# A change to a kernel

A Trainium2 kernel in Tile. Each change is traced through the code before it is run; then its result is given, and at the end why.

## The inputs

From the reference program:

~~~python
D_MODEL = 1024
BATCH = 1
SEQ = 128
DEPTH = 1
DEC_BATCH = 1
DEC_SEQ = 128
PAST_LEN = 128
GRID_W = 64
D_INNER = 2 * D_MODEL
HEAD_DIM = 64
N_HEADS = D_INNER // HEAD_DIM
N_GROUPS = 8
HEADS_PER_GROUP = N_HEADS // N_GROUPS
D_STATE = 128
SSM_CONV = 5
CHUNK = 128
D_XBC = D_INNER + 2 * N_GROUPS * D_STATE
D_CONF = D_MODEL
CONF_KERNEL = 31
N_EXPERTS = 32
TOP_K = 4
D_EXPERT = D_MODEL
SWIGLU_LIMIT = 7.0
SWIGLU_ALPHA = 1.702
D_IN_PROJ = D_INNER + D_XBC + 2 * N_HEADS + 2 * D_CONF + 2 * D_MODEL
EPS = 1e-6
kernel_name = "hybrid_ssd_conformer_moe_diffusion_step"
~~~

The reference program's inputs, by name, type and shape:

~~~text
x_prompt: float32 [1, 128, 1024]
x_sample: float32 [1, 128, 1024]
state_ssm: float32 [1, 1, 2, 32, 64, 128]
c: float32 [1, 1024]
c_ctx: float32 [1024]
w_ada: float32 [1, 1024, 6144]
b_ada: float32 [1, 6144]
norm_mix: float32 [1, 1024]
norm_ffn: float32 [1, 1024]
w_in: float32 [1, 1024, 10304]
ssm_conv_w: float32 [1, 5, 4096]
ssm_conv_b: float32 [1, 4096]
dt_bias: float32 [1, 2, 32]
a_log: float32 [1, 2, 32]
d_skip: float32 [1, 32]
ssm_norm_w: float32 [1, 2048]
w_ssd_out: float32 [1, 2048, 1024]
conf_dw_w: float32 [1, 31, 1024]
conf_dw_b: float32 [1, 1024]
conf_ln_w: float32 [1, 1024]
conf_ln_b: float32 [1, 1024]
w_conf_out: float32 [1, 1024, 1024]
b_conf_out: float32 [1, 1024]
b_gate: float32 [1, 2048]
w_o: float32 [1, 1024, 1024]
w_router: float32 [1, 1024, 32]
b_router: float32 [1, 32]
w_gu: float32 [1, 32, 1024, 2048]
b_gu: float32 [1, 32, 2048]
w_down: float32 [1, 32, 1024, 1024]
b_down: float32 [1, 32, 1024]
norm_final: float32 [1024]
~~~

## The kernel

This version passes the check below. Parts that the changes do not touch are left out, as marked.

~~~python
from contextlib import ExitStack
import numpy as np
import concourse.bass as bass
import concourse.tile as tile
from concourse import mybir
from concourse._compat import with_exitstack
F32 = mybir.dt.float32
F32R = mybir.dt.float32r
BF16 = mybir.dt.bfloat16
I32 = mybir.dt.int32
U32 = mybir.dt.uint32
AF = mybir.ActivationFunctionType
ALU = mybir.AluOpType
PSUM = bass.MemoryType.PSUM
ET = mybir.EngineType
ALL = [ET.PE, ET.DVE, ET.Activation, ET.Pool, ET.SP]
P = 128
D = 1024
KC = D // P
T = 256
NG = 8
NE = 32
TOPK = 4
CAP = 64
# ... lines 25 to 32 left out
REGS = 8
# ... lines 34 to 51 left out
NOUT = 144
@with_exitstack
def hybrid_step(ctx, tc, A):
    nc = tc.nc
    V, S, G, PE = nc.vector, nc.scalar, nc.gpsimd, nc.tensor
    con = ctx.enter_context(tc.tile_pool(name="con", bufs=1))
# ... lines 58 to 60 left out
    mixer = ctx.enter_context(ExitStack())
    mc = mixer.enter_context(tc.tile_pool(name="mc", bufs=1))
    gpool = mixer.enter_context(tc.tile_pool(name="gpool", bufs=1))
    weights = mixer.enter_context(ExitStack())
# ... lines 65 to 67 left out
    phase = weights.enter_context(ExitStack())
# ... lines 69 to 71 left out
    def bank(tag, name, bufs):
        return ps.tile([P, 512], F32, name=name, tag=tag, bufs=bufs)
    last_load = [None]
    def piece(pool, name, src, shape):
        t = pool.tile(shape, F32, name=name, tag="r")
        last_load[0] = nc.sync.dma_start(t, src)
        return t
    cT = s1.tile([P, KC, 2], F32, name="cT", tag="m40", bufs=2)
    nc.sync.dma_start(cT, A["c_pack"])
    xn = keep.tile([P, KC, T], F32, name="xn", tag="xn", bufs=1)
    S.dma_start(xn, A["x_pack"])
    prm = mc.tile([P, NPRM], F32, name="prm", tag="prm")
    S.dma_start(prm, A["prm"])
# ... lines 85 to 91 left out
    ada_w = A["w_ada"].rearrange("l (k p) n -> p (l k) n", p=P)
# ... lines 93 to 120 left out
    half = slice(0, 64), slice(64, P)
# ... lines 122 to 130 left out
    one = con.tile([P, 1], F32, name="one")
    V.memset(one, 1.0)
    b_gt = mc.tile([P, P], BF16, name="b_gt")
    V.tensor_scalar(b_gt, jp, 0.0, None, op0=ALU.is_gt)
    def fill(n, tag, bufs, after=None):
        t = bank(tag, f"fill{tag}{n}", bufs)
        with tc.issue_after(after.ins) if after else ExitStack():
            for _ in range(n):
                ins = PE.matmul(t.rearrange("p (a b) -> p a b", b=P), b_one, b_one.unsqueeze(1).to_broadcast([P, 4, P]),
                                start=True, stop=True, skip_group_check=True)
# ... lines 141 to 145 left out
    for i in range(4):
        r = slice(32 * i, 32 * i + 32)
# ... lines 148 to 155 left out
    def rstd_of(sums, scale, eps, name, n=2):
        v = wk.tile([P, n], F32, name=name + "v", tag="rv", bufs=2)
        V.tensor_scalar(v, sums, scale, eps, op0=ALU.mult, op1=ALU.add)
# ... lines 159 to 166 left out
    def col_sums(out, sq, k, last):
        for s in range(2):
            ins = PE.matmul(out[:, s:s + 1], sq[:, s * P:(s + 1) * P], one,
                            start=(k == 0 and s == 0), stop=last, skip_group_check=True)
        return ins
    th = s1.tile([P, KC, 2], F32, name="th", tag="m41", bufs=2)
    S.activation(th, cT, AF.Tanh, scale=0.5)
# ... lines 174 to 179 left out
    def ada_products(c, w, out, start, stop, r0=0):
        for r, part in enumerate(w, r0):
            for j in range(4):
                PE.matmul(out[32 * j:32 * j + 32, :], sc_[:, 4 * r + j, 6 - 2 * c:38 - 2 * c], part[:, j, :],
                          start=(start and r == 0), stop=(stop and r == 1), skip_group_check=True)
    def to_mod(rows, i, n, by):
        pc = bank("E", f"pc{i}", 1)
        for b in range(4):
            PE.matmul(pc[:, 2 * n * b:2 * n * (b + 1)], rows[:, b * P:(b + 1) * P], selp[:, 0:2 * n], start=True, stop=True)
        V.tensor_tensor(mod.rearrange("p (i b) s -> p i b s", b=4)[:, i:i + (n - 1) * by + 1:by],
                        pc[:, 0:8 * n].rearrange("p (b i s) -> p i b s", b=4, i=n),
                        col("b_ada", 0, 48).rearrange("p (i b) -> p i b", b=4)[:, i:i + (n - 1) * by + 1:by]
                        .unsqueeze(3).to_broadcast([P, n, 4, 2]), ALU.add)
    fill(20, "C", 2)
# ... lines 194 to 203 left out
    fill(8, "C", 2, bcast_rows(rb0, r0))
# ... lines 205 to 210 left out
    def modulate(h, pm, meanwhile=None):
# ... lines 212 to 216 left out
        ks = slice(4 * h, 4 * h + 4)
# ... lines 218 to 220 left out
        for k in range(4 * h, 4 * h + 4):
            for s in range(2):
                sl = slice(s * P, (s + 1) * P)
                (G if k % 4 == 2 else V).tensor_scalar(xn[:, k, sl], xn[:, k, sl], a1[:, k, s:s + 1], mod[:, k, s:s + 1], op0=ALU.mult, op1=ALU.add)
# ... lines 225 to 230 left out
    with tc.issue_after(last_load[0].ins):
        last_load[0] = nc.sync.dma_start(w_dt, A["w_dt"])
        nc.sync.dma_start(hcol, A["head_cols"])
# ... lines 234 to 238 left out
    def split(hi, lo, w, m, ks):
# ... lines 240 to 244 left out
        with tc.issue_after(last_act[0].ins) if m == P and ks.stop - ks.start < KC else ExitStack():
            S.copy(hi[:, ks, 0:m], w[:, ks])
        V.tensor_tensor(lo[:, ks, 0:m], w[:, ks], hi[:, ks, 0:m], ALU.subtract)
    def ahead(n):
        while len(staged) < n:
            w = next(blocks, None)
            if w is None:
                return
            m = w.shape[-1]
            pool = stg[nsplit[0] % len(stg)]
            hi = pool.tile([P, KC, P], F32R, name=f"wh{nsplit[0]}", tag="whi")
            lo = pool.tile([P, KC, P], F32R, name=f"wl{nsplit[0]}", tag="wlo")
            for ks in (slice(0, 4), slice(4, 8)) if nsplit[0] < NSPLIT else (slice(0, KC),):
                if ks.start:
                    late.append((hi, lo, w, m, ks))
                else:
                    split(hi, lo, w, m, ks)
            nsplit[0] += 1
            staged.append((hi, lo, m))
    def proj(out, hi_m, lo_m, first=True, last=True, late=False):
        ahead(1)
        hi, lo, n = staged.pop(0)
        ahead(AHEAD)
        order = [(w, m, k) for ks in ((range(KC - 2), range(KC - 2, KC)) if late else (range(KC),)) for w, m in ((hi, hi_m), (hi, lo_m), (lo, hi_m)) for k in ks]
        for i, (w, m, k) in enumerate(order):
            last_wo[0] = PE.matmul(out, w[:, k, 0:n], m[:, k, :], start=first and i == 0, stop=last and i == len(order) - 1,
                      skip_group_check=True)
    def proj_h(out):
        proj(out, hT[:, 0], hT[:, 1])
    def proj_halves(outs):
        ahead(len(outs))
        pm = bank("D", "pm1", 1)
        w = [load_ada(i) for i in (1, 3)]
        with tc.issue_after(last_load[0].ins):
            for i in range(2):
                last_load[0] = nc.sync.dma_start(first_in[i][:, 4:8], w_in[i][:, 4:8])
        def products(j, h, parts=range(3), ks=range(4)):
            (out, c0), (hi, lo, n) = outs[j], staged[0 if h else j]
            for i in parts:
                wt, m = ((hi, 0), (lo, 0), (hi, 1))[i]
                for k in (4 * h + k for k in ks):
                    PE.matmul(out[0:n, c0:c0 + T], wt[:, k, 0:n], hT[:, m, k, :], start=h + c0 + i == 0 and k == 0,
                              stop=h == 1 and i == 2 and k == KC - 1, skip_group_check=True)
        products(0, 0)
        ada_products(0, w[0], pm, True, False)
        products(1, 0)
        products(2, 0)
        ada_products(1, w[1], pm, False, True)
        products(3, 0, (0, 1))
        split(*late[0])
        modulate(1, pm, lambda: [products(3, 0, (2,)), products(4, 0)])
        for x in late[1:]:
            split(*x)
        for j in range(len(outs)):
            products(j, 1)
            staged.pop(0)
            ahead(AHEAD)
    w_in = A["w_in_pack"]
    w_cf = A["w_conf_out"].rearrange("l (k p) n -> p (l k) n", p=P)
    w_so = A["w_ssd_out"].rearrange("l (k p) n -> p (l k) n", p=P)
    w_o = A["w_o"].rearrange("l (k p) n -> p (l k) n", p=P)
    mx, nun, ready = [], [0], {}
    npc_ins, last_early = [None], [None]
    w_gu, w_dn = A["w_gu"], A["w_down"]
    def place(i, name, h):
        if i < NUNIT - 2:
            return mx[i + 1].tile([P, 4 * D], F32, name=name, tag="w")
        if i == NUNIT - 2:
            return ypool.tile([P, 4 * D], F32, name=name, tag="y")
        if h:
            return keep.tile([P, 2 * D], F32, name=f"{name}b", tag="xn", bufs=1)
        return mx[0].tile([P, 2 * D], F32, name=f"{name}a", tag="w")
    def load_unit(u, h):
        e, c = divmod(u, 6)
        src, k = (w_gu[0, e, 256 * c:256 * c + 256], 2) if c < 4 else (w_dn[0, e, 512 * (c - 4):512 * (c - 3)], 4)
        src = src.rearrange("(p k) n -> p k n", k=k)
        t = place(u % NUNIT, f"w{e}_{c}", h)
        if u % NUNIT == NUNIT - 1:
            k //= 2
            src = src[:, h * k:h * k + k]
        t = t.rearrange("p (k n) -> p k n", k=k)
        step = k // 2 if e == NE - 1 and c > 3 else k
        for i in range(0, k, step):
            npc_ins[0] = nc.sync.dma_start(t[:, i:i + step], src[:, i:i + step])
        return [t[:, i] for i in range(k)]
    def parts(u):
        return range(2 if u % NUNIT == NUNIT - 1 else 1)
    def open_places(*sizes):
        for n in sizes:
            mx.append(ctx.enter_context(tc.tile_pool(name=f"mx{len(mx)}", bufs=1, side="right")))
    def early_pieces(n):
        with tc.issue_after(last_load[0].ins):
            for _ in range(n):
                u, h = early.pop(0)
                ready[u, h] = load_unit(u, h)
                last_early[0] = npc_ins[0]
    early = [(NUNIT - 1, 0), (0, 0), (NUNIT - 2, 0), (1, 0), (2, 0)]
    pieces = {}
    def load_pieces(n):
        for u in range(nun[0], min(n, 6 * NE)):
            for h in parts(u):
                pieces.setdefault(u // 6, []).extend(ready.pop((u, h), None) or load_unit(u, h))
        nun[0] = max(nun[0], n)
    first_in = []
    def weight_blocks():
        def load(name, src):
            w = piece(ring(), name, src, [P, KC, 256])
            return [w[:, :, i * P:(i + 1) * P] for i in range(2)]
        def load_in(i):
            if i < 2:
                with tc.issue_after(last_load[0].ins):
                    w = ring().tile([P, KC, 256], F32, name=f"win{i}", tag="r")
                    last_load[0] = nc.sync.dma_start(w[:, 0:4], w_in[i][:, 0:4])
                first_in.append(w)
                return [w[:, :, j * P:(j + 1) * P] for j in range(2)]
            with tc.issue_after(last_load[0].ins) if i < 4 else ExitStack():
                return load(f"win{i}", w_in[i])
        gp = []
        def gate_blocks(n):
            for _ in range(2 * n):
                if not gp:
                    gp.extend(load_in(32 + gp_n[0]))
                    gp_n[0] += 1
                yield gp.pop(0)
        gp_n = [0]
        yield w_dt
        for c in range(8):
            yield from load_in(c)
        for q in range(4):
            for i in range(6):
                yield from load_in(8 + 6 * q + i)
            yield from gate_blocks(GATES[q])
        yield from gate_blocks(8 - sum(GATES))
        for c in range(8):
            w = load(f"wso{c}", w_so[:, c // 4 * KC:(c // 4 + 1) * KC, c % 4 * 256:(c % 4 + 1) * 256])
            early_pieces({2: 1, 3: 1, 5: 1}.get(c, 0))
            yield from w
        for c in range(4):
            w = piece(ring(), f"wcf{c}", w_cf[:, c // 2 * 4:c // 2 * 4 + 4, c % 2 * 512:(c % 2 + 1) * 512], [P, 4, 512])
            w = w.rearrange("p k (i n) -> p i k n", n=P)
            yield w[:, 0:2]
            yield w[:, 2:4]
        for c in range(4):
            with tc.issue_after(last_early[0].ins) if c == 1 else ExitStack():
                w = load(f"wo{c}", w_o[:, :, c * 256:(c + 1) * 256])
            yield from w
    blocks = weight_blocks()
    cw = s1.tile([P, 192], F32, name="cw")
    V.tensor_scalar(cw, col("conv_w", 0, 192), 0.5, None, op0=ALU.mult)
    bg = mc.tile([P, 16], F32, name="bg")
    V.tensor_scalar(bg, col("b_gate", 0, 16), 0.5, None, op0=ALU.mult)
    pdt = bank("A", "pdt", 3)
    first_glu = [bank("A", f"pglu{j}", 3) for j in range(2)]
    with tc.manual_schedule(engines={mybir.EngineType.PE}):
        proj_halves([(pdt, 0)] + [(pg, c) for pg in first_glu for c in (0, T)])
    nega = s1.tile([64, 1], F32, name="nega")
    S.activation(nega, hcol[:, 1:2], AF.Exp)
    V.tensor_scalar(nega, nega, -1.0, None, op0=ALU.mult)
    x_ = s1.tile([64, T], F32, name="dtx", tag="cacc", bufs=2)
    S.activation(x_, pdt[0:64, 0:T], AF.Identity, bias=hcol[:, 0:1])
    u_ = s1.tile([64, T], F32, name="dtu", tag="cacc", bufs=2)
    V.scalar_tensor_tensor(u_, x_, -1.0, x_, op0=ALU.mult, op1=ALU.min)
    S.activation(u_, u_, AF.Exp)
    z_ = s1.tile([64, T], F32, name="dtz", tag="ctan", bufs=2)
# ... lines 409 to 449 left out
    def conv_load(c):
        buf = (gpool, ypool)[c % 2].tile([P, 2 * 8 * IMW + 1024], F32, name=f"im{c}", tag=("gs", "y")[c % 2])
        im = buf[:, 0:16 * IMW].rearrange("p (b w) -> p b w", b=16)
        src = dru[c].rearrange("(b c) (l w) -> (c l) b w", b=16, l=2)
        for h in range(4):
            nc.sync.dma_start(im[32 * h:32 * h + 32], src[:, :, h:h + IMW])
        return im, buf[:, 16 * IMW:]
    def conv_tile31(t, im, wst):
        with tc.issue_after(last_act[0].ins):
# ... lines 459 to 463 left out
        pc = bank("C", f"pcv{t}", 2)
        for h in range(2):
            for j in range(4):
                for b in range(4):
                    PE.matmul(pc[32 * b:32 * b + 32, h * NOUT:(h + 1) * NOUT], wst[:, 4 * h + b, j, :],
                              im[:, 8 * (t % 2) + 4 * h + b, 4 * j:4 * j + NOUT],
                              start=(j == 0), stop=(j == 3), skip_group_check=True)
            S.activation(cq[:, t, h, :], pc[:, h * NOUT:(h + 1) * NOUT], AF.Identity, bias=col("dw_b", 2 * t + h))
# ... lines 472 to 488 left out
    def glu(j):
# ... lines 490 to 492 left out
        else:
            pg = bank("A", f"pglu{j}", 3)
# ... lines 495 to 503 left out
        for r in range(2):
            o = SEG_IN + SEG[1 + r]
            sl = slice(P + 64 * r, P + 64 * r + 64)
            V.scalar_tensor_tensor(up[:, :, o:o + 32], t[:, sl].rearrange("p (n l) -> p l n", l=2), 1.0,
                                   pg[:, sl].rearrange("p (n l) -> p l n", l=2),
# ... lines 509 to 513 left out
    def zgate(j):
        pz = bank("A", f"pz{j}", 3)
# ... lines 516 to 519 left out
        S.activation(t, pz, AF.Tanh, scale=0.5)
# ... lines 521 to 524 left out
    def conv_tile(acc, i, src, t):
        src = src.rearrange("p (s l) -> p s l", s=2)
        S.activation(acc[:, i], src, AF.Identity, scale=cw[:, 64 + t:65 + t], bias=cw[:, 160 + t:161 + t])
        for k in (0, 1, 3, 4):
            o = k - 2
            a, b = max(0, -o), P - max(0, o)
            V.scalar_tensor_tensor(acc[:, i, :, a:b], src[:, :, a + o:b + o], cw[:, k * 32 + t:k * 32 + t + 1],
# ... lines 532 to 538 left out
    def xbc(g):
        out = []
        for name, tiles in (("xs", (2 * g, 2 * g + 1)), ("bc", (16 + g, 24 + g))):
            pp = bank("A", f"p{name}{g}", 3)
# ... lines 543 to 550 left out
    def ssd_group(g):
        xs, bc = ssd_in[g]
        h0 = s1.tile([P, 2, 256], F32, name=f"h0_{g}", tag="h0", bufs=2)
        with tc.issue_after(last_act[0].ins):
            S.dma_start(h0, A["state_pack"][g])
        ptx = bank("C", f"ptx{g}", 2)
# ... lines 557 to 562 left out
        pG = bank("C", f"pG{g}", 2)
# ... lines 564 to 579 left out
        py = bank("D", f"py{g}", 1)
# ... lines 581 to 584 left out
        for s in range(2):
# ... lines 586 to 592 left out
            for i, (d, l, w, m) in enumerate(((0, 1, 0, m4[0][:, 1]), (1, 0, 3, m4[1][:, 0]), (0, 1, 1, ac[0][:, 0]),
                                              (1, 0, 2, ac[1][:, 1]), (0, 0, 1, m4[0][:, 0]), (1, 1, 2, m4[1][:, 1]))):
                PE.matmul(psv[:, :, half[l]], r_half[:, w:w + 2].rearrange("p a k -> p (a k)"), m,
                          start=i == 0, stop=i == 5, skip_group_check=True)
# ... lines 597 to 601 left out
            for t in range(2):
                for hh in range(2):
                    h = 2 * t + hh
                    PE.matmul(pyv[64 * hh:64 * hh + 64, t, s, :], xt[:, s, h, :], pm[:, h, :],
                              start=not started, stop=False, skip_group_check=True)
# ... lines 607 to 614 left out
        pyo = bank("C", f"pyo{g}", 2)
# ... lines 616 to 622 left out
        for t in range(2):
            PE.matmul(pyv[:, t, 1, :], yo[:, 0, 2 * t:2 * t + 2, :], ident, start=False, stop=True, skip_group_check=True)
        yield
        pst = bank("C", f"pst{g}", 2)
# ... lines 627 to 632 left out
        S.dma_start(A["o_state"][g], sto)
# ... lines 634 to 656 left out
    def layer_norm():
# ... lines 658 to 660 left out
        cs = xc.rearrange("p k t -> p (k t)")[:, 0:8 * NOUT].rearrange("p (k t) -> p k t", k=4)
        parts = ((0, 64, 0), (P, 32, SEG[1]), (P + 64, 32, SEG[2]))
        add_tiles(cs, cu, False)
        ct = cs[:, 2:4].rearrange("p k t -> p (k t)")[:, 0:T]
        for t, n, a in parts:
            c0, c1 = (cs[:, i].rearrange("p (l n) -> p n l", l=2)[:, a:a + n] for i in range(2))
# ... lines 667 to 690 left out
        for k in range(0, KC, 2):
            two = xc[:, k:k + 2]
            V.tensor_tensor(two, two, rbl[:, None, 0:T].to_broadcast([P, 2, T]), ALU.mult)
            for i in (k, k + 1):
                S.activation(xc[:, i, :], xc[:, i, :], AF.Identity, scale=lnh[:, i:i + 1], bias=lnh[:, 8 + i:9 + i])
            S.activation(xt2[:, k:k + 2], two, AF.Tanh)
            V.scalar_tensor_tensor(two, xt2[:, k:k + 2], 1.0, two, op0=ALU.add, op1=ALU.mult)
            yield
    conv_q, ssd_q, ssd_in, loaded = [conv()], [], {}, {}
    def step(q, n):
# ... lines 701 to 706 left out
    def run(unit, steps=2):
        for _ in unit:
            step(ssd_q, steps)
    def ada_unit(i):
        c = i % 4
        out = bank("C", f"pm{i}", 2)
# ... lines 713 to 725 left out
    def split_bias():
        f = s1.tile([P, 512], F32, name="bf", tag="sto", bufs=1)
        nc.sync.dma_start(f, A["b_gu"][0].rearrange("e (q n) -> (e q) n", q=4))
# ... lines 729 to 734 left out
    for j in range(KC):
        if j == 6:
            with tc.issue_after(last_load[0].ins):
                split_bias()
        if j == 3:
            with tc.issue_after(last_load[0].ins):
                nc.sync.dma_start(w_cd, A["conv_pack"])
                nc.sync.dma_start(w_r, A["w_router"].rearrange("l (k p) e -> p (l k) e", p=P))
                nc.sync.dma_start(b_r, A["b_router"])
        for n, _ in enumerate(glu(j)):
            step(conv_q, 1)
            if n == 0 and j % 2 == 0 and j:
                loaded[j // 2 - 1] = conv_load(j // 2 - 1)
    def gates(j):
        pg = bank("A", f"pgt{j}", 3)
        for i in range(2):
            o = pg[:, i * T:(i + 1) * T]
            proj_h(o)
            S.activation(gt[:, j + i, :], o, AF.Tanh, scale=0.5, bias=bg[:, j + i:j + i + 1])
            yield
    gate_q = list(range(0, 16, 2))
    for g in range(NG):
        if g:
            ada[4 + g] = load_ada(4 + g)
        for n, _ in enumerate(xbc(g)):
            step(conv_q, 1)
            step(ssd_q, 2)
            if g == n == 0:
                loaded[3] = conv_load(3)
        if g == 0:
            step(conv_q, 1000)
# ... lines 766 to 781 left out
    step(ssd_q, 1000)
    phase.close()
    s2 = phase.enter_context(tc.tile_pool(name="s2", bufs=1))
    sc = phase.enter_context(ExitStack())
    s3 = sc.enter_context(tc.tile_pool(name="s3", bufs=1))
    chl = [pool.tile([P, 2, 4, T], F32R, name=f"chl{h}", tag="chl") for h, pool in enumerate((s3, s2))]
    sy = [phase.enter_context(ExitStack()) for _ in range(2)][::-1]
# ... lines 789 to 791 left out
    for h in range(4):
        sl, k = slice(4 * h, 4 * h + 4), slice(4 * (h % 2), 4 * (h % 2) + 4)
        hi, lo = (yhl[h // 2][:, i, k] for i in range(2))
        S.copy(hi, yT[:, sl])
        V.tensor_tensor(lo, yT[:, sl], hi, ALU.subtract)
# ... lines 797 to 803 left out
    pos = [bank("A", f"pso{j}", 3) if j < 6 else bank("B", f"pso{j}", 1) for j in range(0, KC, 2)]
    def ssd_out(hf):
        for j in range(KC):
            o = pos[j // 2][:, j % 2 * T:(j % 2 + 1) * T]
            proj(o, yhl[hf][:, 0], yhl[hf][:, 1], first=hf == 0 and j % 2 == 0, last=hf == 1)
# ... lines 809 to 818 left out
    step(ssd_q, 1000)
    xT = keep.tile([P, KC, T], F32, name="xT", tag="cu")
    S.dma_start(xT, A["x_pack"])
# ... lines 822 to 825 left out
    pcs = [bank("A", f"pcf{j}", 3) if j < 6 else bank("B", f"pcf{j}", 1) for j in range(0, KC, 2)]
    def proj_pair(j, hf):
# ... lines 828 to 830 left out
        for i in range(2):
            order = [(w, m, k) for w, m in ((hi, 0), (hi, 1), (lo, 0)) for k in range(4)]
            for a, (w, m, k) in enumerate(order):
                PE.matmul(pcs[j // 2][:, i * T:(i + 1) * T], w[:, 4 * i + k], chl[hf][:, m, k], start=hf + i + a == 0,
                          stop=hf == 1 and a == len(order) - 1, skip_group_check=True)
    for j in range(0, KC, 2):
        proj_pair(j, 0)
        for i in (j, j + 1):
            S.activation(gt[:, i], gt[:, i], AF.Identity, bias=col("b_conf", i))
            V.scalar_tensor_tensor(gt[:, i], gt[:, 8 + i], col("b_conf", i), gt[:, i], op0=ALU.mult, op1=ALU.add)
    sc.close()
    for j in range(KC):
        if j % 2 == 0:
            proj_pair(j, 1)
        o = pcs[j // 2][:, (j % 2) * T:(j % 2 + 1) * T]
# ... lines 846 to 863 left out
    PE.matmul(plr[0:2, 0:NE], one[0:1].to_broadcast([1, 2]), b_r, start=False, stop=True)
# ... lines 865 to 868 left out
    PE.matmul(plb[:, 0:2 * NE], one[0:2].to_broadcast([2, P]), lgr.rearrange("p s e -> p (s e)"), start=True, stop=True)
# ... lines 870 to 872 left out
    def shift_rows(i):
        pt = bank("A", f"psh{i}", 3)
# ... lines 875 to 877 left out
        with tc.issue_after(last_h2T.ins):
# ... lines 879 to 888 left out
    for j in range(KC):
        o = bank("A", f"pwo{j}", 3)[:, 0:T]
        with tc.issue_after(last_wo[0].ins) if j == 2 else ExitStack():
            proj(o, mhl[:, 0], mhl[:, 1], late=j < 2)
        for s in range(2):
            sl = slice(s * P, (s + 1) * P)
            V.scalar_tensor_tensor(xT[:, j, sl], o[:, sl], g1h[:, j, s:s + 1], xT[:, j, sl], op0=ALU.mult, op1=ALU.add)
        sq = mc.tile([P, T], F32, name=f"xsq{j}", tag="mj", bufs=2)
        last_sq = S.activation(sq, xT[:, j, :], AF.Square)
        for s in range(2):
            sl = slice(s * P, (s + 1) * P)
            if j < KC - 1:
                S.activation(h2T[:, j, sl], xT[:, j, sl], AF.Copy, scale=a2[:, j, s:s + 1])
            else:
                last_h2T = V.tensor_scalar(h2T[:, j, sl], xT[:, j, sl], a2[:, j, s:s + 1], None, op0=ALU.mult)
# ... lines 904 to 911 left out
        with tc.issue_after(stats.ins) if j == KC - 1 else ExitStack():
            for s in range(2):
                PE.matmul(plg[:, s * NE:(s + 1) * NE], h2T[:, j, s * P:(s + 1) * P], w_r[:, j, :],
                          start=(j == 0 and s == 0), stop=(j == KC - 1), skip_group_check=True)
    with tc.issue_after(stats.ins):
        pth = [by_token(1, "C", 2), by_token(3, "C", 2), by_token(5, "B", 1)]
# ... lines 918 to 922 left out
    for ins, engine in ((stats, ET.PE), (last_h2T, ET.DVE), (last_sq, ET.Activation), (r2_ins, ET.Pool), (npc_ins[0], ET.SP)):
        with tc.issue_after(ins.ins):
# ... lines 925 to 933 left out
    def sum_choices(out, x, by=None):
        eq, two = x[:, :, 0:4], x[:, :, 4:6]
        V.tensor_tensor(eq, iof[:, None, None, 0:NE].to_broadcast([P, 2, TOPK, NE]),
                        ix[:, :, 0:TOPK].unsqueeze(3).to_broadcast([P, 2, TOPK, NE]), ALU.is_equal)
        if by is not None:
            V.tensor_tensor(eq, eq, by.unsqueeze(3).to_broadcast([P, 2, TOPK, NE]), ALU.mult)
        V.tensor_tensor(two, eq[:, :, 0:2], eq[:, :, 2:4], ALU.add)
        return V.tensor_tensor(out, two[:, :, 0], two[:, :, 1], ALU.add)
# ... lines 942 to 950 left out
    fill(4, "A", 3, last_pth[0])
    shift_rows(1)
    with tc.issue_after(pp_ins.ins):
# ... lines 954 to 957 left out
    def combine():
# ... lines 959 to 962 left out
        for s in range(2):
            S.activation(pr[:, s], m8[:, s, 0:TOPK], AF.Exp, bias=ngm[:, s:s + 1], accum_out=tot[:, s:s + 1])
# ... lines 965 to 973 left out
    with tc.issue_after(g1_ins.ins):
# ... lines 975 to 982 left out
    def h2_tiles(q, after):
        sl = slice(q * T, (q + 1) * T)
        with tc.issue_after(after.ins):
            for s in range(2):
                V.scalar_tensor_tensor(h2[:, s, sl], pth[q][:, s], r2[:, s:s + 1], shift[:, s, sl], op0=ALU.mult, op1=ALU.add)
    for q, after in enumerate((last_sel, g1_ins, nmore_ins, nmore_ins)):
        h2_tiles(q, after)
    mixer.close()
    sm = ctx.enter_context(tc.tile_pool(name="sm", bufs=1))
    open_places(2)
    def add_gated(k, s, x):
        sl = slice(s * P, (s + 1) * P)
        V.scalar_tensor_tensor(xT[:, k, sl], x, fin[:, s, k:k + 1], xT[:, k, sl], op0=ALU.mult, op1=ALU.add)
    def add_tiles_gated(ks, pc):
        for i, k in enumerate(ks):
            for s in range(2):
                add_gated(k, s, pc[:, i * T + s * P:i * T + (s + 1) * P])
    def bias_products(spare):
        b_dn = con.tile([P, D // 4], F32, name="b_dn", tag="g1_0")
        S.dma_start(b_dn, A["b_down_pack"])
        pct = bank("E", "pct", 1)
        for q in range(4):
            for s in range(2):
                PE.matmul(pct[q * NE:(q + 1) * NE, s * P:(s + 1) * P], comb[:, s], ident, start=True, stop=True,
                          skip_group_check=True)
        cbT = spare[:, 0:2 * P].rearrange("e (s t) -> e s t", s=2)
        V.tensor_copy(cbT, pct[:, 0:2 * P].rearrange("e (s t) -> e s t", s=2))
        rows = [slice(k // 2 * NE, (k // 2 + 1) * NE) for k in range(KC)]
        return [(b_dn[r, k % 2 * P:(k % 2 + 1) * P], cbT[r]) for k, r in enumerate(rows)]
    def gather(g1, xg, n, name, qs=(0, 1)):
        for q in qs:
            step = 2 if n == CAP and q == 0 else 4
            for k0 in range(0, 4, step):
                pgx = bank("C", f"{name}p{q}{k0}", 2)
                for s in range(2):
                    for k in range(step):
                        c0 = (4 * q + k0 + k) // 2 * 256
                        PE.matmul(pgx[:, k * n:(k + 1) * n], h2[:, s, c0 + k % 2:c0 + 256:2], g1[:, s],
                                  start=(s == 0 and k == 0), stop=(s == 1), skip_group_check=True)
                (S.copy if q or step - k0 == 2 else V.tensor_copy)(
                    xg[:, 4 * q + k0:4 * q + k0 + step], pgx[:, 0:step * n].rearrange("p (k c) -> p k c", c=n))
    def up_banks(e, name):
        return [bank("B", f"{name}{i}", 1) if e % 2 and i else bank("A", f"{name}{i}", 3) for i in range(2)]
    def over_banks(name, n):
        return [bank(t, f"{name}{i}", b) for i, (t, b) in enumerate((("D", 1), ("C", 2), ("C", 2), ("E", 1))[0:n])]
    def expert_up(e, xg, w, banks, m, after=None, half_way=None, gate_first=False):
# ... lines 1029 to 1031 left out
        def rows(k, i):
            for q in range(nq):
                c0 = i * D + part[q] * wd
                PE.matmul(banks[i][m * q:m * q + m, 0:wd], xg[:, k, :], w[k][:, c0:c0 + wd],
                          start=(k == 0), stop=False, skip_group_check=True)
        def bias(i):
            for q in range(nq):
                c0 = i * D + part[q] * wd
                PE.matmul(banks[i][m * q:m * q + m, 0:wd], sel3[:, e:e + 1].to_broadcast([96, m]), b3[:, c0:c0 + wd],
                          start=False, stop=True, skip_group_check=True)
        together = KC - 2 if gate_first else KC
        for k in range(together):
            if half_way and k == KC // 2 - 1:
                half_way()
            with tc.issue_after(after.ins) if after else ExitStack():
                for i in range(2):
                    rows(k, i)
        for i in range(2):
            for k in range(together, KC):
                rows(k, i)
            bias(i)
        return banks
    def expert_act(banks, name, m, tag="gm", gate_first=False):
        wd = D * m // P
        gm = sm.tile([P, wd], F32, name=name + "gm", tag=tag, bufs=1)
        tg, um = (sm.tile([P, 512], F32, name=name + n, tag=t, bufs=1)[:, 0:wd] for n, t in (("tg", "aT"), ("um", "um")))
        V.tensor_scalar(gm, banks[0][:, 0:wd], 7.0, None, op0=ALU.min)
        S.activation(tg, gm, AF.Tanh, scale=0.851)
        if gate_first:
            V.scalar_tensor_tensor(gm, tg, 1.0, gm, op0=ALU.add, op1=ALU.mult)
        V.tensor_scalar(um, banks[1][:, 0:wd], 7.0, -7.0, op0=ALU.min, op1=ALU.max)
        if not gate_first:
            V.scalar_tensor_tensor(gm, tg, 1.0, gm, op0=ALU.add, op1=ALU.mult)
        last_act_ins[0] = V.scalar_tensor_tensor(gm, um, 1.0, gm, op0=ALU.add, op1=ALU.mult)
        return gm
    last_act_ins = [None]
    def slots_of(out, e, poss):
        for s in range(2):
            n, m = out[s].shape[1:]
            V.tensor_scalar(out[s], iof[:, None, 0:m].to_broadcast([P, n, m]), poss[s], half[:, s, e:e + 1],
                            op0=ALU.is_equal, op1=ALU.mult)
    def scatter_pair(e):
        sg = sm.tile([P, 2, 4, CAP], F32, name=f"sg{e}", tag="um", bufs=1)
        for i in range(2):
            slots_of([sg[:, s, 1:3] if i else sg[:, s, 0:4:3] for s in range(2)], e + i,
                     [pos[:, s, e + i:e + i + 1] for s in range(2)])
        pst = bank("E", f"pst{e}", 1)
        for s in range(2):
            for q in range(2):
                PE.transpose(pst[:, (2 * q + s) * P:(2 * q + s + 1) * P],
                             sg[:, s, 2 * q:2 * q + 2].rearrange("p a c -> p (a c)"), ident)
        sT[e] = sm.tile([P, 2, 2, P], F32, name=f"sT{e}", tag="sT", bufs=1)
        S.copy(sT[e], pst.rearrange("p (q s t) -> p q s t", s=2, q=2))
    def transposed(gm, name, m, tag="aT", bufs=1):
        wd = D * m // P
        n = wd // 4
        pat = bank("E", name + "pat", 1)[:, 0:wd]
        aT = sm.tile([P, 512], F32, name=name + "aT", tag=tag, bufs=bufs)[:, 0:wd]
        for i in range(4):
            for r in range(0, P, n):
                r = slice(r, r + n)
                if n == P:
                    PE.transpose(pat[:, i * n:(i + 1) * n], gm[:, i::4], ident)
                else:
                    PE.matmul(pat[r, i * n:(i + 1) * n], gm[r, i::4], ident[r, r], start=True, stop=True, skip_group_check=True)
        S.copy(aT, pat)
        return [aT[:, i * n + h * m:i * n + h * m + m] for h in range(2) for i in range(4)]
    def down_products(at, w, py, m, swap):
        nq = P // m
        wd = D // nq
        for k in range(KC):
            for q in range(nq):
                c0 = (q ^ swap) * wd
                last = PE.matmul(py[m * q:m * q + m, 0:wd], at[k], w[KC + k][:, c0:c0 + wd],
                                 start=(k == 0), stop=(k == KC - 1), skip_group_check=True)
        return last
    def keep_y(ys, py, swap, cols=slice(0, 512)):
# ... lines 1109 to 1124 stand in the diff
        xg = sm.tile([P, KC, 2 * CAP], F32, name=f"xg{e}", tag="xg", bufs=2)
        g1 = sm.tile([P, 2, 2, CAP], F32, name=f"g1_{e}", tag="g1", bufs=1)
        V.tensor_tensor(g1, iof[:, None, None, :].to_broadcast([P, 2, 2, CAP]),
                        pos[:, :, e:e + 2].unsqueeze(3).to_broadcast([P, 2, 2, CAP]), ALU.is_equal)
        gather(g1.rearrange("p s e c -> p s (e c)"), xg, 2 * CAP, f"xg{e}")
        for i in range(2):
            xgs[e + i] = xg[:, :, i * CAP:(i + 1) * CAP]
    def gather_first(e, qs=(0, 1)):
        if e:
            V.tensor_tensor(g1_0[:, :, e], iof[:, None, :].to_broadcast([P, 2, CAP]),
                            pos[:, :, e:e + 1].to_broadcast([P, 2, CAP]), ALU.is_equal)
        xgs[e] = xg0[:, :, e * CAP:(e + 1) * CAP]
        gather(g1_0[:, :, e], xgs[e], CAP, f"xg0{e}", qs)
    def overflow(e, w, more):
        over = sm.tile([P, 2], F32, name=f"over{e}", tag="over", bufs=1)
        V.tensor_scalar(over, pos[:, :, e], float(OVER - CAP), None, op0=ALU.add)
        with tc.If(more > 0, label=f"over{e}"):
            xo = sm.tile([P, P // OVER, D * OVER // P // P, OVER], F32, name=f"xo{e}", tag="xg", bufs=2)
            tc.mark_branch_hint_location(f"more{e}", "LikelyTaken", ALL)
            overflow_pass(e, w, over, f"r{e}", xo)
            with tc.If(more > 1, label=f"more{e}"):
                with tc.For_i(1, more, 1):
                    overflow_pass(e, w, over, f"q{e}", xo)
        if e < NE - 1:
            tc.mark_branch_hint_location(f"over{e + 1}", "LikelyTaken", ALL)
    def overflow_pass(e, w, over, n, xo):
        m, nq, wd = OVER, P // OVER, D * OVER // P
        V.tensor_scalar(over, over, -float(OVER), None, op0=ALU.add)
        gx = sm.tile([P, 2, m], F32, name=f"gx{n}", tag="g1", bufs=1)
        for s in range(2):
            V.tensor_scalar(gx[:, s], iof[:, 0:m], over[:, s:s + 1], None, op0=ALU.is_equal)
        px = bank("C", f"px{n}", 2)
        for s in range(2):
            for q in range(nq):
                PE.matmul(px[m * q:m * q + m, 0:wd], gx[:, s], h2[:, s, q * wd:(q + 1) * wd],
                          start=(s == 0), stop=(s == 1), skip_group_check=True)
        xs = sm.tile([P, wd], F32, name=f"xs{n}", tag="um", bufs=1)
        V.tensor_copy(xs, px[:, 0:wd])
        pxt = bank("C", f"pxt{n}", 2)
        for c in range(wd // P):
            PE.transpose(pxt[:, c * P:(c + 1) * P], xs[:, c::2], ident)
        S.copy(xo, pxt[:, 0:wd].rearrange("p (c q s) -> p q c s", q=nq, s=m))
        go = expert_act(expert_up(e, xo.rearrange("p q c s -> p (q c) s"), w, over_banks(f"{n}pgu", 2), m), n, m, tag="go")
        sg = sm.tile([P, 2, nq, m], F32, name=f"so{n}", tag="um", bufs=1)
        slots_of([sg[:, s] for s in range(2)], e, [over[:, s:s + 1] for s in range(2)])
        pst = bank("E", f"pso{n}", 1)
        for s in range(2):
            PE.transpose(pst[:, s * P:(s + 1) * P], sg[:, s].rearrange("p a c -> p (a c)"), ident)
        sT = sm.tile([P, 2, P], F32, name=f"sTo{n}", tag="g1", bufs=1)
        S.copy(sT, pst[:, 0:2 * P].rearrange("p (s t) -> p s t", s=2))
        yo = sm.tile([P, wd], F32, name=f"yo{n}", tag="um", bufs=1)
        py = bank("D", f"{n}py", 1)
        down_products(transposed(go, n, m), w, py, m, 0)
        S.copy(yo, py[:, 0:wd])
        pcs = over_banks(f"{n}pc", nq)
        for i in range(2):
            for c in (0, 64):
                for q in range(nq):
                    r = slice(m * q, m * q + m)
                    c0 = i * P + c
                    PE.matmul(pcs[q][c:c + 64, i * T:(i + 1) * T], yo[r, c0:c0 + 64], sT[r], start=True, stop=True)
        for q in range(nq):
            add_tiles_gated((2 * q, 2 * q + 1), pcs[q])
    xg0 = sm.tile([P, KC, 2 * CAP], F32, name="xg0", tag="xg", bufs=2)
    xgs, acts, ys, sT = {}, {}, {}, {}
    gather_first(0, (0,))
    def new_y(e):
        return [sm.tile([P, 512], F32, name=f"y{e}{q}", tag=f"y{q}", bufs=1) for q in range(2)]
    def down(e):
        if e % 2 == 0:
            ys[e] = new_y(e)
        gm, w = acts.pop(e)
        py = bank("D", f"e{e}py", 1)
        last = down_products(transposed(gm, f"e{e}", CAP), w, py, CAP, e % 2)
        if e < NE - 1:
            keep_y(ys[e - e % 2], py, e % 2)
        else:
            last_y.append(py)
        return last
    def up(e):
        return expert_up(e, xgs.pop(e), w, up_banks(e, f"e{e}pgu"), CAP, last,
                         (lambda: gather_first(0, (1,)), lambda: down(0))[e] if e < 2 else None, e == NE - 1)
    def add_pair(e):
        return add_out(pair_products(sT[e], ys[e]), f"e{e}")
    def expert(e):
        nonlocal w, last, mores
        w = pieces.setdefault(e, [])
        if e <= 1:
            load_pieces(6 * e + 6)
        if e % REGS == 0:
            _, mores = nc.values_load_multi_w_load_instructions(
                nmore[0:1, e:e + REGS], min_val=0, max_val=(T - CAP) // OVER,
                skip_runtime_bounds_check_because="a sum of that many comparisons")
        more = mores[e % REGS]
        if e == 0:
            with tc.issue_after(nmore_ins.ins):
                combine()
        if e == NE - 1:
            spare = place(6 * NE % NUNIT, "spare", 0)
            bias = bias_products(spare)
        if e > 1:
            last = down(e - 1)
            if e % 2:
# ... lines 1228 to 1233 stand in the diff
        if e == 0:
            gather_first(1)
        if e == 1:
            scatter_pair(e - 1)
        acts[e] = (expert_act(banks, f"e{e}", CAP, gate_first=e == NE - 1), w)
        if e % 2 == 0:
            if e:
                last = add_pair(e - 2)
# ... lines 1242 to 1249 stand in the diff
    def gates_by_slot(spare):
        for s in range(2):
            t = spare[:, 512 + 512 * s:1024 + 512 * s]
            for h in range(2):
                pt = bank("C", f"pgs{s}{h}", 2)
                for k in range(4):
                    PE.transpose(pt[:, k * P:(k + 1) * P], fin[:, s, 4 * h + k:4 * h + k + 1].to_broadcast([P, P]), ident)
                S.copy(t[own(1, h)], pt[own(1, h)])
            gslot.append(t)
    w = last = mores = None
    last_y = []
    for e in range(NE):
        with tc.manual_schedule(engines={mybir.EngineType.PE}):
            expert(e)
    def finale():
        down(NE - 1)
        py = last_y[0]
        sl = sT[NE - 2]
        t = place((6 * NE + 1) % NUNIT, "fin1", 0)
        yg = [t[:, 512 * s:512 * s + 512] for s in range(2)]
        xs, sq = {}, {}
        places = (t[:, 2 * D:], place((6 * NE + 2) % NUNIT, "fin2", 0))
        for s in range(2):
            for h in range(2):
                xs[s, h], sq[s, h] = (places[s][:, (2 * i + h) * 512:(2 * i + h + 1) * 512].rearrange("p (k t) -> p k t", t=P) for i in range(2))
        for s in range(2):
# ... lines 1276 to 1288 stand in the diff
                V.tensor_tensor(xs[s, h], pcs[s, h], xT[:, 4 * h:4 * h + 4, s * P:(s + 1) * P], ALU.add)
                S.activation(sq[s, h], xs[s, h], AF.Square)
        for s in range(2):
            for h in range(2):
                for k in range(4):
                    PE.matmul(ss[:, s * P:(s + 1) * P], one.to_broadcast([P, P]), sq[s, h][:, k],
                              start=(h == 0 and k == 0), stop=(h == 1 and k == 3), skip_group_check=True)
        for s in range(2):
            for h in range(2):
                V.tensor_tensor(xs[s, h], xs[s, h], fin[:, 2, 4 * h:4 * h + 4].unsqueeze(2).to_broadcast([P, 4, P]), ALU.mult)
            v = yg[0][:, s * P:(s + 1) * P]
            V.tensor_scalar(v, ss[:, s * P:(s + 1) * P], 1.0 / D, EPS, op0=ALU.mult, op1=ALU.add)
            G.tensor_tensor(v, v, mhalf[:, 0:1].to_broadcast([P, P]), ALU.pow)
            for h in range(2):
                V.tensor_tensor(xs[s, h], xs[s, h], v.unsqueeze(1).to_broadcast([P, 4, P]), ALU.mult)
                nc.sync.dma_start(A["o_tokens"][512 * h:512 * h + 512, s * P:(s + 1) * P].rearrange("(k p) t -> p k t", p=P), xs[s, h])
    with tc.manual_schedule(engines={mybir.EngineType.PE}):
        finale()
def layout(inputs):
    a = {k: np.asarray(v) for k, v in inputs.items()}
    def cols(v):
        return np.ascontiguousarray(v.reshape(-1, P).T)
    w_in = a["w_in"][0]
    xo, bo, co, go, ao = 2048, 4096, 5120, 6208, 8256
    order = []
    for c in range(8):
        order += [(go + P * c, P), (go + D + P * c, P)]
    for q in range(4):
        for part in (2 * q, None, 2 * q + 1):
            if part is None:
                order.append((512 * q, 512))
            else:
                order += [(xo + 256 * part, 256), (bo + P * part, P), (co + P * part, P)]
    order.append((ao, 2048))
    idx = np.concatenate([np.arange(o, o + n) for o, n in order])
    w_in_pack = w_in[:, idx].reshape(KC, P, -1, 256).transpose(2, 1, 0, 3)
    dw_b = np.repeat(a["conf_dw_b"].reshape(KC, 2, 64), 2, axis=2).reshape(-1, P).T
    prm = np.concatenate([
        cols(a["ssm_conv_w"]), cols(a["ssm_conv_b"]), dw_b,
        cols(a["conf_ln_w"]), cols(a["conf_ln_b"]), cols(a["b_conf_out"]), cols(a["b_gate"]),
        cols(a["ssm_norm_w"]), cols(a["norm_mix"]), cols(a["norm_ffn"]), cols(a["b_ada"]),
        cols(np.repeat(a["d_skip"].reshape(-1), 64)), cols(a["norm_final"])], axis=1)
    c_pack = np.zeros((P, KC, 2), np.float32)
    c_pack[:, :, 0] = cols(a["c_ctx"])
    c_pack[:, :, 1] = cols(a["c"])
    x = np.concatenate([a["x_prompt"][0], a["x_sample"][0]])
    x_pack = x.reshape(T, KC, P).transpose(2, 1, 0)
    st = a["state_ssm"][0, 0].reshape(2, NG, 256, P)
    state_pack = st.transpose(1, 3, 0, 2)
    taps = np.zeros((34, D), np.float32)
    taps[1:32] = a["conf_dw_w"].reshape(31, D)
    s_, l_, j_, f_ = np.meshgrid(np.arange(4), np.arange(2), np.arange(4), np.arange(2), indexing="ij")
    tap = 2 * (s_ + 4 * j_) - l_ - f_ + 1
    conv_pack = taps[tap + 1].reshape(4, 2, 4, 2, KC, 8, 16).transpose(0, 6, 1, 4, 5, 2, 3).reshape(P, KC, 64)
    ins = {
        "conv_pack": conv_pack,
        "c_pack": c_pack, "x_pack": x_pack, "prm": prm,
        "head_cols": np.stack([a["dt_bias"].reshape(-1), a["a_log"].reshape(-1)], axis=1),
        "w_dt": w_in[:, 6144:6208].reshape(KC, P, 64).transpose(1, 0, 2),
        "w_in_pack": w_in_pack, "state_pack": state_pack,
        "b_down_pack": a["b_down"][0].reshape(NE, 4, D // 4).transpose(1, 0, 2).reshape(P, D // 4),
    }
    for k in ("w_ada", "w_ssd_out", "w_conf_out", "w_o", "w_router", "b_router", "w_gu", "b_gu", "w_down"):
        ins[k] = a[k]
    return {k: np.ascontiguousarray(v) for k, v in ins.items()}
_OUTS = {"o_tokens": (D, T), "o_state": (NG, P, 512)}
def build(nc, ins):
    A = {k: nc.dram_tensor(f"in_{k}", v.shape, mybir.dt.from_np(v.dtype), kind="ExternalInput").ap()
         for k, v in ins.items()}
    for k, shape in _OUTS.items():
        A[k] = nc.dram_tensor(k, shape, F32, kind="ExternalOutput").ap()
    with tile.TileContext(nc, schedule_with_timeline_sim=True) as tc:
        hybrid_step(tc, A)
def kernel(**inputs):
    import concourse.bacc as _bacc
    from concourse.bass_utils import run_bass_kernel_spmd as _run
    ins = layout(inputs)
    nc = _bacc.Bacc("TRN2", target_bir_lowering=False, num_devices=1, dynamic_dma_scratch_size=DMA_SCRATCH)
# ... lines 1367 to 1373 left out
~~~

## The check

Each version is built for the chip and then run in the instruction-level simulator with its race detector on. The run must end, and the outputs must be finite and agree with the reference within bounds. A version can fail by a data race, a semaphore race, a deadlock, NaN or inf, wrong values, a read of memory that it has not written, or a refusal by the build. The simulator fills memory that was never written with NaN and refuses most reads of bytes that still belong to an earlier tile. Tile gives a tile its slot at its first write; tiles of one tag take their slots in the order in which the code first writes them, while other ready work may be reordered; a deadlock over slots is found when the kernel is built.

## Change 1, to the kernel above

~~~diff
--- before.py
+++ after.py
@@ -1109,16 +1109,21 @@
         for q in range(2):
             r = slice(CAP * q, CAP * (q + 1))
             (V.tensor_copy if q else S.copy)(ys[q ^ swap][r, cols], py[r, cols])
-    def add_out(products, name, tags="CCCC", more=None, after=None):
+    def add_out(products, name):
         for j in range(0, KC, 2):
-            pc = bank(tags[j // 2], f"{name}pc{j}", 3 if tags[j // 2] == "A" else 2)
+            pc = bank("C", f"{name}pc{j}", 2)
             for i in range(2):
-                ins = PE.matmul(pc[:, i * T:(i + 1) * T], *products[j + i], start=True, stop=not more)
-                if more:
-                    ins = PE.matmul(pc[:, i * T:(i + 1) * T], *more[j + i], start=False, stop=True)
+                ins = PE.matmul(pc[:, i * T:(i + 1) * T], *products[j + i], start=True, stop=True)
+            add_tiles_gated((j, j + 1), pc)
+        return ins
+    def add_two(one, two, cs, tag, bufs, after=None):
+        for c in cs:
+            pc = bank(tag, f"papc{c}", bufs)
+            for x in (one, two):
+                for i in range(2):
+                    PE.matmul(pc[:, i * T:(i + 1) * T], *x[c + 4 * i], start=x is one, stop=x is two, skip_group_check=True)
             with tc.issue_after(after.ins) if after else ExitStack():
-                add_tiles_gated((j, j + 1), pc)
-        return ins
+                add_tiles_gated((c, c + 4), pc)
     def pair_products(sT, ys):
         return [(ys[k // 4][:, k % 4 * P:(k % 4 + 1) * P], sT[:, k // 4]) for k in range(KC)]
     def gather_slots(e):
@@ -1228,6 +1233,8 @@
                 scatter_pair(e - 1)
             if e == NE - 1:
                 gates_by_slot(spare)
+                first = [(ys[e - 1][k // 4][own(0, k // 4), k % 4 * P:(k % 4 + 1) * P], sT[e - 1][own(0, k // 4), k // 4]) for k in range(KC)]
+                add_two(bias, first, (0, 1), "C", 2)
             load_pieces(6 * e + NUNIT)
         overflow(e, w, more)
         banks = up(e)
@@ -1242,8 +1249,7 @@
         elif e < NE - 1:
             gather_slots(e + 1)
         else:
-            first = [(ys[e - 1][k // 4][own(0, k // 4), k % 4 * P:(k % 4 + 1) * P], sT[e - 1][own(0, k // 4), k // 4]) for k in range(KC)]
-            add_out(bias, "pa", "CCAA", first, last_act_ins[0])
+            add_two(bias, first, (2, 3), "A", 3, last_act_ins[0])
     def own(i, h):
         return slice(CAP, P) if i ^ h else slice(0, CAP)
     gslot = []
@@ -1276,13 +1282,14 @@
             V.tensor_tensor(yg[s], py, gslot[s], ALU.mult)
         pcs = {}
         for s in range(2):
+            pc = [bank("CA"[s], f"pcl{s}{h}", 3 if s else 2) for h in range(2)]
+            for k in range(4):
+                for h in range(2):
+                    r = own(1, h)
+                    PE.matmul(pc[h][:, k * P:(k + 1) * P], yg[s][r, k * P:(k + 1) * P], sl[r, h, s], start=True, stop=True,
+                              skip_group_check=True)
             for h in range(2):
-                pc = bank("CA"[s], f"pcl{s}{h}", 3 if s else 2)
-                r = own(1, h)
-                for k in range(4):
-                    PE.matmul(pc[:, k * P:(k + 1) * P], yg[s][r, k * P:(k + 1) * P], sl[r, h, s], start=True, stop=True,
-                              skip_group_check=True)
-                pcs[s, h] = pc.rearrange("p (k t) -> p k t", t=P)
+                pcs[s, h] = pc[h].rearrange("p (k t) -> p k t", t=P)
         ss = bank("E", "ssl", 1)
         for s in range(2):
             for h in range(2):
~~~

### Trace

1. The diff, hunk by hunk.
 - `add_out` loses `tags`, `more` and `after`. It always takes tag "C" with 2 bufs, one start/stop matmul per half bank.
 - New `add_two(one, two, cs, tag, bufs, after)`: a [P, 512] F32 bank `papc{c}` per c, four matmuls, then `add_tiles_gated((c, c + 4), pc)`.
 - In `expert`, at e = 31, `first` moves up to just after `gates_by_slot(spare)`, followed by `add_two(bias, first, (0, 1), "C", 2)`.
 - The tail branch of `expert` becomes `add_two(bias, first, (2, 3), "A", 3, last_act_ins[0])`.
 - In `finale`, both banks of one s are taken first. The loops over k and h swap nesting, and `pcs[s, h]` is set afterwards.

2. `add_out` remains for pairs. `add_pair` calls `add_out(pair_products(sT[e], ys[e]), f"e{e}")`, which uses neither `more` nor `tags`. For j = 0, 2, 4, 6 it puts products j and j + 1 in columns 0:256 and 256:512. The second start clears the bank's written bits but not its data, and no later accumulation targets the first half. It closes with `start=True, stop=True`.

3. Names and sources of the moved `first`. At e = 31, e - 1 = 30, and `last = down(e - 1)` runs earlier in the same `expert` call. `keep_y` with swap 0 writes `ys[30][0]` rows 0:64 for q = 0 and `ys[30][1]` rows 64:128 for q = 1. `own(0, 0)` is slice(0, 64) and `own(0, 1)` is slice(64, 128), so exactly those rows are read. `sT[30]` comes from `scatter_pair(e - 1)`, the context line above. `bias` is set at `bias = bias_products(spare)`, before the `if e > 1` block. `own` is a later def in the enclosing function, bound before the loop calls `expert`. All reads have an earlier writer.

4. Indices of `add_two`. For c = 0 the halves take `x[0]` and `x[4]`; for c = 1, `x[1]` and `x[5]`; for c = 2, `x[2]` and `x[6]`; for c = 3, `x[3]` and `x[7]`. `add_tiles_gated((c, c + 4), pc)` enumerates i = 0 as tile c at columns 0:256 and i = 1 as tile c + 4 at 256:512. The eight tiles are each added once, and the mapping agrees.

5. Written bits over those four matmuls. The lines are `for x in (one, two):`, `for i in range(2):` and `start=x is one, stop=x is two`. Is each half's bias still marked written when its second product arrives? For c = 0:
 - bias, i = 0: start=True. Clears the bank's bits, writes columns 0:256 and sets their bits.
 - bias, i = 1: start=True. Clears the bits again, writes columns 256:512 and sets only theirs.
 - first, i = 0: start=False onto columns 0:256, whose bits are now clear.
 - first, i = 1: start=False onto columns 256:512, whose bits are set, so it adds.

6. The Trainium skill's PSUM page states that `first_mm` clears the bits of the whole 2 KiB bank over the written quadrants, and that a matmul without it overwrites where the bit is clear. `pc` is 512 F32 = 2,048 bytes, one bank. Each output covers all 128 partitions, since the stationary operands have 128 columns. Both starts therefore clear all four quadrants. The third matmul overwrites the bias product of tile c. The same happens for c = 1, 2 and 3, so tiles 0 to 3 lose the gated `b_down` term, while tiles 4 to 7 keep it. The removed loop finished bias and `more` for i = 0 before the start of i = 1, so it did not have this interleaving.

7. Does anything report it sooner? `skip_group_check=True` is new on these matmuls, so the group check is skipped. The bytes in columns 0:256 are finite and written, so no NaN or unwritten read follows. The result is a finite sum without the bias.

8. Row tiles. For c = 0 the bias operands lie in rows 0:32 and 64:96, and the `first` operands in rows 0:64 and 64:128, yet both halves write one bank. The skill warns that different row tiles may not write one bank at the same time, and a chip could raise a collision here. The old order paired products j and j + 1, which share a row slice (k // 2, and k // 4), so it did not place disjoint row tiles back to back in one bank. Whether the check's race detector follows overlap between two TensorE matmuls is not shown by the printed lines. This is a possible second fault, dependent on overlap in time.

9. Slots. At e = 31, `up_banks` takes one "A" bank and one "B" bank. `papc2` and `papc3` take the other two of three "A" slots, and their DVE reads are queued behind `last_act_ins[0]`, which the preceding `expert_act` issues. On "C", `gates_by_slot` banks are each evacuated by `S.copy` before `papc0` and `papc1` need slots, and these are read by the `V` adds that follow them. No cycle is seen.

10. `finale`. For s = 0, `pcl00` and `pcl01` fill both "C" slots; for s = 1, two of three "A" slots. `own(1, 0)` is rows 64:128 and `own(1, 1)` is rows 0:64, each with its own bank, so the interleaved row tiles do not share a bank. Each 128-column product is complete with start and stop both True; later starts clear bits, not data. The later `V.tensor_tensor` reads `pcs[s, h]` after both are set. It closes.

11. Size of the error. The missing term is the combined `b_down` of the four chosen experts, scaled by the gate in `fin`, on half of the channels; it also enters the final norm's sum of squares. Input values are not printed, so only a zero or very small bias would hide it. `layout` does pass `b_down` as a real input.

12. Weighing. Step 6 is certain on every schedule, because TensorE matmuls run in program order and PE is manually scheduled. Step 8 needs a detector for row-tile overlap and is less sure. The forecast is finite but wrong tokens, from the second start in `add_two` clearing the first half's bits.

Verdict before the run: it gives wrong values (chance of passing: 6 in 100).

### Result

The version failed with a data race.

~~~text
PsumBankConflict: PSUM bank conflict (core 0): PE WRITE(papc0_22490) and the earlier PE WRITE(papc0_22490) both use PSUM bank 0, partitions 0-31, and nothing orders them: the earlier instruction is PE instruction #6031 and engine PE is only synchronized with PE instructions through #6026. PSUM collision: two Tensor Engine matmuls from different row tiles (stationary operands at SBUF partitions 0 and 64, tiling mode 32x128) write the same PSUM bank quadrant (partitions 0-127 and 0-127) without ordering. The PE array runs different row tiles of one tiling mode concurrently; on trn2 this is NRT error 1004 (PSUM_COLLISION) at 4 or more fp32 columns per matmul and silently wrong sums at 1-2 columns.
Prior Instruction I-22491 :  PE Matmult wait:S[Activation_49]>=918 out=[dt.float32@papc0_22490_set:[[512, 128], [1, 256]]] in=[dt.float32@spare_22413_set:[[4096, 32], [1, 256]], dt.float32@b_dn_22414_set:[[256, 32], [1, 128]]] start_tensor_calc=True stop_tensor_calc=False tile_size=(32, 128) tile_position=(0, 0) 
Current Instruction I-22492 :  PE Matmult out=[dt.float32@papc0_22490_set+256:[[512, 128], [1, 256]]] in=[dt.float32@spare_22413_set+262144:[[4096, 32], [1, 256]], dt.float32@b_dn_22414_set+16384:[[256, 32], [1, 128]]] start_tensor_calc=True stop_tensor_calc=False tile_size=(32, 128) tile_position=(64, 0) 
~~~

## Trying a fix

Step 8 found it: #6031 reads stationary partitions 0:32, the current matmul 64:96, both tiling mode 32x128, both writing papc0_22490, bank 0. Each half needs its own bank, pairing c with c + 1. The repeated start of steps 5 and 6 must go too.

~~~diff
--- before.py
+++ after.py
@@ -1118,11 +1118,12 @@
         return ins
     def add_two(one, two, cs, tag, bufs, after=None):
-        for c in cs:
-            pc = bank(tag, f"papc{c}", bufs)
-            for x in (one, two):
-                for i in range(2):
-                    PE.matmul(pc[:, i * T:(i + 1) * T], *x[c + 4 * i], start=x is one, stop=x is two, skip_group_check=True)
+        pc = [bank(tag, f"papc{cs[0]}{h}", bufs) for h in range(2)]
+        for x in (one, two):
+            for i, c in enumerate(cs):
+                for h in range(2):
+                    PE.matmul(pc[h][:, i * T:(i + 1) * T], *x[c + 4 * h], start=x is one and i == 0, stop=x is two, skip_group_check=True)
+        for h in range(2):
             with tc.issue_after(after.ins) if after else ExitStack():
-                add_tiles_gated((c, c + 4), pc)
+                add_tiles_gated([c + 4 * h for c in cs], pc[h])
     def pair_products(sT, ys):
         return [(ys[k // 4][:, k % 4 * P:(k % 4 + 1) * P], sT[:, k // 4]) for k in range(KC)]
~~~

Neighbouring matmuls still alternate row tiles, now into separate banks; within a bank each mode uses one row tile. One start per bank lets the second bias half write on clear bits and both `first` products add. The 32-row and 64-row products still meet in one bank, as they did in the passing `add_out`. Two banks are held together, which fits 2 "C" slots and the two free "A" slots. The remaining risk is the new interleaving or the moved `first`. Chance of passing: 88 in 100.

The patched version passed the check.

The pass confirms that one bank per half removes the conflict and that the outputs agree, though the patched version was not run on a chip. The patch cures the fault: the two halves' row tiles still alternate, now in different banks. The single start was not tested alone.

## Why change 1 failed

The deciding rule stands in the message and on the Trainium skill's PSUM page: row tiles of one tiling mode may run concurrently, and two of them may not write one bank quadrant together. By that page the fault is real on a chip: error 1004 at 4 or more fp32 columns, and here there are 256. Before the change, `add_out` paired products j and j + 1, whose operands share a row slice.

The trace in hindsight. Step 8 reached the colliding pair with the right rows, 0:32 and 64:96, but left it open with "Whether the check's race detector follows overlap between two TensorE matmuls is not shown". Step 12 then ranked it below step 6, holding that it "needs a detector for row-tile overlap". Program order does not keep two row tiles apart, and the check reports this conflict as a data race. The two bias matmuls are adjacent, in one tiling mode, with no wait between. The conflict is met at the second of them, before any output is compared. Step 8's "dependent on overlap in time" is false for this check, which fails the pair because nothing orders them, and step 12's forecast of wrong tokens named the wrong failure.

Step 7 asked what would report sooner and considered only the group check, NaN and unwritten reads, not the race detector.

The fault of steps 5 and 6 is real by the `first_mm` rule that step 6 gives, though no run reached its effect. The patched version does not have it: in each bank only i = 0 of `one` starts, and i = 1 overwrites columns whose bits are clear.

To carry over. When matmuls come to write one PSUM bank, list each one's stationary start partition, its tile size and the quadrants it writes: two in different row tiles of one tiling mode that write the same quadrant can collide unless a wait or an explicit drain orders them, and the check reports this before any wrong sum is compared.
